# Hybrid mLSTM and Hyena block with a Strassen-type MLP

A Trainium2 kernel in Tile, and a series of changes to it. Each change is traced through the code, then its result is given.

The kernel normalises the input and projects it on PE, with each fp32 operand split into a rounded high part and a low remainder. It then runs a Hyena long convolution and a four-head chunked mLSTM, and joins the two in `out_proj`. The MLP forms each block product from seven smaller products in `up_step`, in the order 1, 2, 6, 5, 7, 4, 3, and the first such step is interleaved with the last rows of `out_proj`. DMA queues load and store, Activation, Pool and DVE make the splits, DVE combines PSUM banks, and intermediates pass through DRAM tiles. Tile pools with a fixed number of slots per tag, together with tracked dependencies, order the work; inside `manual_schedule` the named engines keep the written order.

## The inputs

The reference program's inputs, by name, type and shape:

~~~text
x: float32 [1, 2048, 1024]
norm_mix_pre: float32 [1024]
norm_mix_post: float32 [1024]
norm_mlp_pre: float32 [1024]
norm_mlp_post: float32 [1024]
w_in: float32 [1024, 3600]
b_gates: float32 [16]
conv_w: float32 [3, 2560]
conv_b: float32 [2560]
mlstm_norm_w: float32 [512]
hyena_norm_w: float32 [512]
filt_w1: float32 [33, 64]
filt_b1: float32 [64]
filt_w2: float32 [64, 64]
filt_b2: float32 [64]
filt_w3: float32 [64, 64]
filt_b3: float32 [64]
filt_w4: float32 [64, 2048]
filt_freq: float32 [3, 64]
filt_bias: float32 [2, 512]
w_out: float32 [1024, 1024]
w_mlp_in: float32 [1024, 4096]
w_mlp_out: float32 [4096, 1024]
~~~

## The kernel

This version passes the check below. Parts that the changes do not touch are left out, as marked.

~~~python
import math
from contextlib import ExitStack
import numpy as np
import concourse.bass as bass
from concourse import mybir
F32 = mybir.dt.float32
F32R = mybir.dt.float32r
AF = mybir.ActivationFunctionType
ALU = mybir.AluOpType
AX = mybir.AxisListType
PSUM = bass.MemoryType.PSUM
DRAM = bass.MemoryType.DRAM
S = 2048
D = 1024
DFF = 4096
NIN = 3600
EPS = 1e-6
KSCALE = 128.0 ** -0.5
MAGIC = 12582912.0
TWO_PI = 6.283185005187988
BIG = 1e30
SPLIT = {"w4", "s1k"}
def _round_f32r(x):
    u = np.ascontiguousarray(x, dtype=np.float32).view(np.uint32).astype(np.uint64)
    u = (u + 0x7FF + ((u >> 12) & 1)) & 0xFFFFF000
    return u.astype(np.uint32).view(np.float32)
# ... lines 27 to 120 left out
class Builder:
    def __init__(self, nc, tc, io, out):
        self.nc, self.tc, self.io, self.out = nc, tc, io, out
        self.pe, self.dve, self.act, self.pool = nc.tensor, nc.vector, nc.scalar, nc.gpsimd
    def mm3(self, ps, w, x, first, last):
# ... lines 126 to 131 left out
        pe.matmul(ps, w[0], x[0], start=False, stop=last)
    def split(self, hi, lo, src, eng_lo=None, eng_hi=None):
        eng_hi = eng_hi or self.act
        if eng_hi is self.act:
            self.act.copy(hi, src)
        else:
            eng_hi.tensor_copy(hi, src)
        (eng_lo or self.dve).tensor_tensor(lo, src, hi.bitcast(F32), ALU.subtract)
    def operand(self, wk, src, name, bufs, eng_lo=None, eng_hi=None, tags=None):
# ... lines 141 to 143 left out
        hi, lo = (wk.tile(list(src.shape), F32R, tag=t, name=t, bufs=n) for t, n in zip(tags, bufs))
        self.split(hi, lo, src, eng_lo, eng_hi)
        return hi, lo
    def stage_const(self, wk, name, src, shape, bufs):
        parts = name in SPLIT
        t = wk.tile(shape + [256 if parts else 128], F32R if parts else F32, tag="c" + name, name="c" + name, bufs=bufs)
# ... lines 150 to 154 left out
    def loaded(self, wk, src, shape, tag, bufs):
        t = wk.tile(shape, F32, tag=tag, name=tag, bufs=bufs)
        self.load(t, src)
        return t
    def parts(self, wk, src, tag, bufs, eng_hi=None, eng_lo=None):
        hi, lo = (wk.tile(list(src.shape), F32R, tag=tag, name=tag, bufs=bufs) for _ in range(2))
        self.split(hi, lo, src, eng_lo, eng_hi)
        return hi, lo
    @staticmethod
    def pick(name, c):
        return (c[:, 0:128], c[:, 128:256]) if name in SPLIT else c
    @staticmethod
    def skew(n, lag, early, late, cost=1.0):
        held = {}
        for i in range(n + lag):
# ... lines 170 to 186 left out
    def load(self, out, in_):
        self.nc.sync.dma_start(out, in_)
    def store(self, out, in_):
        self.nc.scalar.dma_start(out, in_)
    def rstd(self, pool, ss, n, w, tag):
        sd = pool.tile([128, w], F32, tag=tag + "_sd", name=tag + "_sd")
        self.act.activation(sd, ss, AF.Sqrt, scale=1.0 / n, bias=self.eps)
        r = pool.tile([128, w], F32, tag=tag + "_r", name=tag + "_r")
        self.dve.reciprocal(r, sd)
        return r
    def build(self):
        tc, nc = self.tc, self.nc
        with ExitStack() as c:
            cp = c.enter_context(tc.tile_pool(name="cp", bufs=1))
            dr = c.enter_context(tc.tile_pool(name="dr", bufs=1, space=DRAM))
            self.cp = cp
            self.eps = cp.tile([128, 1], F32, name="eps")
            nc.vector.memset(self.eps, EPS)
            self.eye = cp.tile([128, 128], F32, name="eye")
            self.load(self.eye, self.io["c_eye"])
            self.small = [cp.tile(shape, F32, name=name) for name, shape in (
                ("st", [128, 2]), ("ms", [128, 2]), ("sr", [8, 16, 2]), ("mr", [8, 17]), ("gm", [128, 1]), ("dc", [128, 1]))]
            self.cp_bg = cp.tile([128, 16], F32, name="bg")
            self.cw = cp.tile([128, 20, 4], F32, name="cw")
            self.nw = cp.tile([128, 8], F32, name="nw")
            dt = self.dt = lambda shape, name, dtype=F32: dr.tile(shape, dtype, name=name)
# ... lines 213 to 215 left out
            self.vo = dt([S, 1024], "vo")
            self.mrow = dt([128, 128], "mrow")
            self.irow = dt([128, 128], "irow")
            self.ym = dt([S, 512], "ym")
            self.x1 = dt([16, 128, D], "x1")
# ... lines 221 to 223 left out
            hp = hs.enter_context(tc.tile_pool(name="hp", bufs=1))
            self.hn = [[hp.tile([128, 8, 512], F32R, name=f"hn{b}{e}") for e in range(2)] for b in range(4)]
            with ExitStack() as c2:
                self.pw = pj.enter_context(tc.tile_pool(name="pwk", bufs=2))
                self.pp = pj.enter_context(tc.tile_pool(name="pps", bufs=4, space=PSUM))
# ... lines 229 to 233 left out
                self.drive(work, (1.55 * n for n in self.filters(c2, consts)))
            self.gates_done = False
            gp = c.enter_context(tc.tile_pool(name="gp", bufs=1, side="right"))
            self.qt = gp.tile([128, 4, 128], F32, name="qt")
            self.decay = gp.tile([128, 128], F32, name="decay")
            self.nw1 = gp.tile([128, 8], F32, name="nw1")
            self.yw = gp.tile([128, 8], F32, name="yw")
            self.s1i = gp.tile([128, 2, 128], F32, name="s1i")
            hy, early, late, ms = (c.enter_context(ExitStack()) for _ in range(4))
            for i, n in enumerate(("mlstm_norm_w", "hyena_norm_w")):
                self.load(self.yw[:, 4 * i:4 * i + 4], self.io[n].rearrange("(k p) -> p k", p=128))
            self.load(self.nw1, self.io["norm_mlp_pre"].rearrange("(k p) -> p k", p=128))
            hyp = (hy.enter_context(tc.tile_pool(name="hwk", bufs=2, side="right", reuse_waits="tile")),
                   hy.enter_context(tc.tile_pool(name="hps", bufs=3, space=PSUM, side="right")))
            with tc.manual_schedule():
                self.drive(work, self.long_conv(hyp, hy, early))
                for _ in work:
                    pass
            pj.close()
            hs.close()
            op = self.op = late.enter_context(tc.tile_pool(name="opre", bufs=1, side="right"))
            self.ahead = {k: op.tile([128, D], F32, name=f"wf{k}") for k in range(4, 8)}
            self.ahead["gate", 0] = op.tile([128, 2, 512], F32, name="rd0"), op.tile([128, 512], F32, name="xg0")
            self.ahead["y"] = [op.tile([128, 4, 128], F32R, name=f"y0{e}") for e in range(2)]
            self.mtail = late.enter_context(tc.tile_pool(name="mtail", bufs=2, side="right"))
            self.mwk = ms.enter_context(tc.tile_pool(name="mwk", bufs=2))
            self.mps = ms.enter_context(tc.tile_pool(name="mps", bufs=5, space=PSUM))
            self.mlstm()
            ms.close()
            self.mpk.close()
            self.h1p = c.enter_context(tc.tile_pool(name="h1p", bufs=2, space=PSUM))
            oc = ExitStack()
            self.hq = c.enter_context(tc.tile_pool(name="hmq", bufs=1))
            self.hm_pool = {i: self.hq for i in range(3, 8)}
            out = self.out_proj(oc)
            for _ in range(6):
                next(out)
            late.close()
            early.close()
            hp = c.enter_context(tc.tile_pool(name="hmp", bufs=1, side="right"))
            self.hm_pool.update({i: hp for i in (1, 2)})
            self.hm = {}
            self.cb = c.enter_context(tc.tile_pool(name="cb", bufs=1, side="right"))
            for _ in out:
                pass
            self.mlp()
    def project(self):
        values = self.values_project()
        yield from self.convolved([*range(8, 20), *range(8)], values)
        yield from values
    def long_conv(self, pools, hy, early):
        yield from self.hyena(pools)
        hy.close()
        self.mearly = early.enter_context(self.tc.tile_pool(name="mearly", bufs=1, side="right"))
        self.mpk = early.enter_context(ExitStack())
        self.mps0 = self.mpk.enter_context(self.tc.tile_pool(name="mps0", bufs=1, space=PSUM, side="right"))
        self.mh = [{} for _ in range(4)]
        self.head_loads(0, "kvq")
        yield 14.0
        while not self.gates_done:
            yield 1.0
        for g in (0, 3, 1, 2):
            self.turned(0, g)
            yield 2.5
    def filters(self, c, consts):
        tc = self.tc
        kp = c.enter_context(tc.tile_pool(name="kp", bufs=1, side="right"))
        wk = c.enter_context(tc.tile_pool(name="kwk", bufs=2, side="right"))
        ps = c.enter_context(tc.tile_pool(name="kps", bufs=2, space=PSUM, side="right"))
        yield from self.filter_net(kp, wk, ps, consts)
        yield from self.filter_spectra(kp, wk, ps, c.enter_context(tc.tile_pool(name="kmps", bufs=1, space=PSUM, side="right")))
    def filter_loads(self, c):
        tc, io, pool = self.tc, self.io, self.pool
        kp = c.enter_context(tc.tile_pool(name="kc", bufs=1, side="right"))
        w1 = kp.tile([66, 128], F32, name="w1")
        w23 = kp.tile([128, 2, 128], F32, name="w23")
        pool.memset(w1, 0.0)
        pool.memset(w23, 0.0)
        bf = kp.tile([128, 6], F32, name="bf")
        for i in range(2):
            o = 64 * i
            self.load(w1[33 * i:33 * i + 33, o:o + 64], io["filt_w1"])
            self.load(w23[o:o + 64, 0, o:o + 64], io["filt_w2"])
            self.load(w23[o:o + 64, 1, o:o + 64], io["filt_w3"])
            self.load(bf[o:o + 64, 3:6], io["filt_freq"].rearrange("n f -> f n"))
            for n in range(3):
                self.load(bf[o:o + 64, n:n + 1], io[f"filt_b{n + 1}"].unsqueeze(1))
        return w1, w23, bf
    def filter_net(self, kp, wk, ps, consts):
        io = self.io
        pe, dve, act, pool = self.pe, self.dve, self.act, self.pool
        w1, w23, bf = consts
        dve.tensor_scalar(bf[:, 3:6], bf[:, 3:6], 1.0 / (2.0 * math.pi), None, ALU.mult)
        hid = self.hid = kp.tile([128, S], F32, name="hid")
        for n in range(3):
            w = w1 if n == 0 else w23[:, n - 1, :]
            for q in range(4):
                cs = slice(q * 512, q * 512 + 512)
                rows = 66 if n == 0 else 128
                if n == 0:
                    self.load(hid[0:66, cs], io["c_z"][:, cs])
                pt = ps.tile([128, 512], F32, tag="k", name="pt")
                pe.matmul(pt, w, hid[0:rows, cs], start=True, stop=True)
                yv = wk.tile([128, 512], F32, tag="his1k", name="yv")
                dve.tensor_scalar(yv, pt, bf[:, n:n + 1], bf[:, 3 + n:4 + n], ALU.add, ALU.mult)
                kv = wk.tile([128, 512], F32, tag="ew", name="kv")
# ... lines 340 to 344 left out
    def filter_spectra(self, kp, wk, ps, ps2):
        io, hid = self.io, self.hid
        pe, dve, act, pool = self.pe, self.dve, self.act, self.pool
        w4f = wk.tile([128, 1024], F32, name="w4f", tag="kst")
# ... lines 349 to 351 left out
        delta = kp.tile([128, 512], F32, name="delta")
        self.load(delta, io["c_delta"][0].partition_broadcast(128))
        tcol = kp.tile([128, 32], F32, name="tcol")
# ... lines 355 to 358 left out
        NB = 3
        lt = [[kp.tile([128, 2, 64], F32R if parts else F32, name=f"lt{i}{e}") for e in range(1 + parts)]
# ... lines 361 to 364 left out
        def filt(i):
            g, o = divmod(i, 2)
            lg = lt[g % NB]
            if o == 0:
# ... lines 369 to 376 left out
                ew[g] = wk.tile([128, 512], F32, tag="ew", name="ew")
                act.activation(ew[g], delta, AF.Exp, scale=tcol[:, g:g + 1])
            lw = tuple(e.rearrange("p b a -> p (b a)") for e in lg)
            pt = ps.tile([128, 512], F32, tag="k", name="pt")
# ... lines 381 to 385 left out
            kt = wk.tile([128, 512], F32, tag="kt", name="kt", bufs=1)
            dve.tensor_tensor(kt, pt, ew[g], ALU.mult)
            if g == 0:
                fb = wk.tile([1, 512], F32, tag="ew", name="fb")
# ... lines 390 to 392 left out
        def spread(i, x):
            g, o = divmod(i, 2)
            p2 = ps2.tile([128, 512], F32, tag="k2", name="p2")
            self.mm3(p2, s1k, x, True, True)
            if o == 0:
                ew["st"] = wk.tile([128, 2, 512], F32, tag="kst", name="kst", bufs=2)
# ... lines 399 to 404 left out
    def norm_tile(self, wk, xt, wb, tag, bufs=2):
        ss = wk.tile([128, 1], F32, tag=tag + "ss", name="ss")
        xn = wk.tile([128, D], F32, tag=tag + "xn", name="xn", bufs=bufs)
# ... lines 408 to 411 left out
    def transpose_split(self, ps, xn, hi, lo, c0, tag="tp", bufs=2):
        for half in range(2):
            pt = ps.tile([128, 512], F32, tag=tag, name="ptp", bufs=bufs).rearrange("p (q c) -> p q c", q=4)
# ... lines 415 to 420 left out
    def normalise(self, c, conv):
        tc, io = self.tc, self.io
        act, dve = self.act, self.dve
        wk = c.enter_context(tc.tile_pool(name="nwk", bufs=2))
        ps = c.enter_context(tc.tile_pool(name="nps", bufs=3, space=PSUM, side="right"))
        xs = {}
        def fetch(t):
            xs[t] = wk.tile([128, D], F32, tag="xt", name="xt", bufs=4)
            self.load(xs[t], io["x"][0, 128 * t:128 * t + 128, :])
# ... lines 430 to 432 left out
        for p in range(9):
# ... lines 434 to 437 left out
            if p < 8:
# ... lines 439 to 441 left out
                ss = wk.tile([128, 2], F32, tag="ss", name="ss")
                for i in range(2):
                    junk = wk.tile([128, D], F32, tag="junk", name="junk", bufs=1)
# ... lines 445 to 457 left out
    def in_weights(self, c0, n):
        wv = self.io["w_in"].rearrange("(k p) c -> p k c", p=128)
        nk = min(8, 520 // n)
        def fetch(q):
            raw = self.pw.tile([128, 520], F32, tag="wf", name="wf")[:, 0:nk * n].rearrange("p (k c) -> p k c", k=nk)
            self.load(raw, wv[:, nk * q:nk * q + nk, c0:c0 + n])
            return raw, self.nw[:, nk * q:nk * q + nk]
        def chunk(fetched):
            raw, nw = fetched
            self.pool.tensor_tensor(raw, raw, nw.unsqueeze(2).to_broadcast([128, nk, n]), ALU.mult)
            w = [self.pw.tile([128, 520], F32R, tag=f"w{e}", name=f"w{e}", bufs=4)[:, 0:nk * n]
# ... lines 469 to 473 left out
    def row_block(chunks, k):
        nk = 8 // len(chunks)
        return tuple(e[:, k % nk, :] for e in chunks[k // nk])
    def hn_tile(self, t, k):
        return tuple(e[:, k, 128 * (t % 4):128 * (t % 4) + 128] for e in self.hn[t // 4])
    def convolved(self, cts, then):
# ... lines 480 to 482 left out
        fetched, weights, pts, ys, sts = {}, {}, {}, {}, {}
        def ahead(c, step):
            if c >= len(cts):
                next(then)
# ... lines 487 to 492 left out
        def of(i):
            return cts[i // 4], i % 4
        def block(i, ks):
            ct, b = of(i)
            if ks[0] == 0:
                pts[i] = self.pp.tile([128, 512], F32, tag="pp", name="pt")
            for k in ks:
                self.mm3(pts[i], self.row_block(weights[i // 4], k), (hn[b][0][:, k, :], hn[b][1][:, k, :]), k == 0, k == 7)
        def centre(i):
            ct, b = of(i)
            yc = ys[i] = wk.tile([128, 512], F32, tag="yc", name="yc", bufs=4)
            act.activation(yc, pts[i], AF.Identity, scale=cw[:, ct, 1:2], bias=cw[:, ct, 3:4])
        def sides(i):
            (ct, b), pt, yc = of(i), pts[i], ys[i]
            def add(y, at, p, src, w):
                dve.scalar_tensor_tensor(y[:, at], p[:, src], cw[:, ct, w:w + 1], y[:, at], ALU.mult, ALU.add)
# ... lines 509 to 515 left out
        def gated(i):
            if of(i)[0] < 8:
                act.activation(ys[i], ys[i], AF.Silu)
        def turn(i):
# ... lines 520 to 522 left out
            pt = sts[i] = self.pp.tile([128, 4, 128], F32, tag="ptt", name="ptt", bufs=1)
            for q in range(4):
                pe.transpose(pt[:, q, :], ys[i][:, 128 * q:128 * q + 128], self.eye)
        def stored(i):
# ... lines 527 to 531 left out
            st = wk.tile([128, 520], F32, tag="vst", name="vst")[:, 0:512].rearrange("p (q c) -> p q c", q=4)
# ... lines 533 to 563 left out
    def values_project(self):
        wk, act, dve, N = self.pw, self.act, self.dve, 260
        raws, chunks, pts, sts = {}, {}, {}, {}
        def fetch(g, q):
            raws[g, q] = self.in_weights(2560 + N * g, N)[0](q)
        def chunk(g, q):
            chunks[g, q] = self.in_weights(2560 + N * g, N)[1](raws.pop((g, q)))
# ... lines 571 to 584 left out
        self.gtile = wk.tile([128, 512], F32, tag="yc", name="gtile", bufs=4)
        self.gin = self.gtile[:, 0:256].rearrange("p (k c) -> p k c", k=2)
        gates = self.gates()
        def width(g):
            return 244 if g == 3 else N
        def block(g, t, ks):
            if ks[0] == 0:
                pts[g, t] = self.pp.tile([128, 512], F32, tag="pp", name="pt")[:, 0:N]
            for k in ks:
                self.mm3(pts[g, t], self.hn_tile(t, k), self.row_block([chunks[g, q] for q in range(4)], k), k == 0, k == 7)
        def outputs(g, t):
            pt, n = pts.pop((g, t)), width(g)
            if t % 2 == 0:
                sts[g, t // 2] = wk.tile([128, 520], F32, tag="vst", name="vst").rearrange("p (u c) -> p u c", u=2)
# ... lines 599 to 643 left out
    def gates(self):
# ... lines 645 to 650 left out
        for _ in range(3):
            t = self.pw.tile([128, 512], F32, tag="yc", name="gt", bufs=4)
# ... lines 653 to 655 left out
        def bank():
            return self.pp.tile([128, 512], F32, tag="pp", name="pg").rearrange("p (q c) -> p q c", q=4)
# ... lines 658 to 682 left out
        dve.tensor_tensor(st[:, 1:2], bc[:, 127:128], cm[:, 127:128], ALU.add)
        self.store(st_d, st)
        yield
        yield
# ... lines 687 to 690 left out
        for i in range(2):
            self.store(m_d[i], mr[:, i:i + 16])
        yield
        yield
        for i in range(2):
            self.load(ms[:, i:i + 1], m_d[i].rearrange("a c -> (a c)").unsqueeze(1))
        yield
        tmp, quant = rc, (r, e, u, l1)
        dve.tensor_scalar(mt, cm, ms[:, 0:1], None, ALU.max)
        act.activation(e, mt, AF.Exp, scale=-1.0, bias=ms[:, 0:1])
        dve.tensor_tensor(tmp, bc, mt, ALU.add)
        act.activation(u, tmp, AF.Exp, scale=-1.0)
        dve.tensor_tensor(gm, bc[:, 127:128], ms[:, 1:2], ALU.subtract)
        act.activation(l1, r, AF.Exp, bias=gm)
        dve.tensor_scalar(l1, l1, KSCALE, None, ALU.mult)
        act.activation(dc, gm, AF.Exp, bias=ms[:, 0:1])
        self.store(de_d, dc)
        yield
        yield
        self.load(self.decay, de_d.rearrange("a b -> (a b)").partition_broadcast(128))
        nat = (li, lf, ones, bc, cm)
        for i in range(5):
            pt = bank()[:, 0, :]
            pe.matmul(pt, quant[i] if i < 4 else mt, permt, start=True, stop=True)
            dve.tensor_copy(nat[i], pt)
            yield
        pt = bank()
        for i in range(4):
            pe.matmul(pt[:, i, 0:64], rev, nat[i][:, 64:128], start=True, stop=True)
            dve.tensor_copy(self.qt[:, i, 0:64], nat[i][:, 0:64])
        dve.tensor_copy(self.qt[:, :, 64:128], pt[:, :, 0:64])
        yield
        pt = bank()[:, 0, :]
        pe.matmul(pt[:, 0:64], rev, cm[:, 64:128], start=True, stop=True)
        dve.tensor_copy(cm[:, 64:128], pt[:, 0:64])
        yield
        for src, tmp, dst in ((cm, mt, self.mrow), (self.qt[:, 1, :], e, self.irow)):
            pt = bank()[:, 0, :]
            pe.transpose(pt, src, self.eye)
            dve.tensor_copy(tmp, pt)
            self.store(dst, tmp)
            yield
        self.gates_done = True
    def mlstm(self):
        LAG, AHEAD = 5, 10
        LOADS = {1: "v1", 5: "q1", 9: "k2", 14: "v2", 19: "q2", 32: "k3", 32 + LAG: "v3", 40: "q3"}
        self.later = []
        for ready in range(AHEAD // 4):
            self.weights(0, ready)
        ready += 1
        self.head_loads(1, "k")
        for step in range(15):
            self.state_step(0, step)
        for n in range(64 + LAG):
            self.now = n
            h, ch = divmod(n, 16)
            while ready < 16 and ready <= (n + AHEAD) // 4:
                self.weights(*divmod(ready, 4))
                ready += 1
            steps = [s for s in (2 * ch - 16, 2 * ch - 15) if h < 3 and 0 <= s < 15]
            if n < 64:
                if steps:
                    self.state_step(h + 1, steps[0])
                self.scores(h, ch)
                if h < 3 and 6 <= ch < 10:
                    self.turned(h + 1, (0, 3, 1, 2)[ch - 6])
            if LAG <= n:
                self.values(*divmod(n - LAG, 16))
            if len(steps) > 1:
                self.state_step(h + 1, steps[1])
            if n in LOADS:
                self.head_loads(int(LOADS[n][1]), LOADS[n][0])
            if 50 <= n < 60:
                self.loads_ahead(n - 50)
            if n in (61, 64, 64 + LAG - 1):
                self.first_gate((61, 64, 64 + LAG - 1).index(n))
            self.issue(n)
        for n in range(64 + LAG, 64 + LAG + 5):
            self.issue(n)
# ... lines 770 to 774 left out
    def head_loads(self, h, which):
        wk, m = self.mwk if h else self.mearly, self.mh[h]
        if "k" in which:
            m["k"] = wk.tile([128, S], F32, tag="k", name="k")
            self.load(m["k"], self.qk[1][h])
        if "v" in which:
            v = m["v"] = wk.tile([128, 16, 129], F32, tag="v", name="v")
            self.load(v[:, :, 0:128], self.vo[:, 128 * h:128 * h + 128].rearrange("(c p) d -> p c d", p=128))
            self.pool.memset(v[:, :, 128:129], 1.0)
        if "q" in which:
            m["q"] = wk.tile([128, S], F32, tag="q", name="q")
            self.load(m["q"], self.qk[0][h])
    def turned(self, h, g):
        m, wk = self.mh[h], self.mearly
        pt = self.mps0.tile([128, 512], F32, tag="kt", name="ptk").rearrange("p (c e) -> p c e", c=4)
# ... lines 790 to 792 left out
        kw = [wk.tile([128, 4, 128], F32, tag=f"kw{d}", name=f"kw{d}", bufs=4) for d in range(2)]
# ... lines 794 to 799 left out
    def state_step(self, h, step):
        m, wk, pool = self.mh[h], self.mwk, self.pool
        if step == 0:
            m["st"] = [wk.tile([128, 16, 129], F32, tag=f"st{d}", name=f"st{d}") for d in range(2)]
# ... lines 804 to 806 left out
        pv = self.mps.tile([128, 512], F32, tag="m", name="pv")[:, 0:258].rearrange("p (d e) -> p d e", d=2)
# ... lines 808 to 816 left out
    def weights(self, h, g):
        m, wk, pool = self.mh[h], self.mwk, self.pool
        mb = m["mb", g] = wk.tile([128, 2, 4, 128], F32, tag="mb", name="mb", bufs=4)
        qs = m["qs", g] = wk.tile([128, 2, 512], F32, tag="qs", name="qs", bufs=5)
# ... lines 821 to 825 left out
        def queries():
            for d, eng in enumerate((pool, pool)):
                eng.tensor_tensor(qs[:, d], qs[:, d], m["q"][:, 512 * g:512 * g + 512], ALU.mult)
        self.later.append((16 * h + 4 * g - 1, queries))
    def scores(self, h, ch):
        m, wk, pe, act = self.mh[h], self.mwk, self.pe, self.act
        g, i = divmod(ch, 4)
        if i == 0:
            m["S"] = self.mps0.tile([128, 4, 128], F32, tag="s", name="pS", bufs=2)
# ... lines 835 to 840 left out
        if i == 3:
            pm = m["pm", g] = wk.tile([128, 2, 4, 128], F32, tag="pm", name="pm")
            self.dve.scalar_tensor_tensor(pm, pS.unsqueeze(1).to_broadcast([128, 2, 4, 128]), KSCALE, mb,
                                          ALU.mult, ALU.mult)
    def values(self, h, ch):
        m, pe, act, dve, pool = self.mh[h], self.pe, self.act, self.dve, self.pool
        g, i = divmod(ch, 4)
        if i == 0:
            m["hs"] = self.mtail.tile([128, 4, 128], F32, tag="ht", name="ht", bufs=3)
        hs, pm, qs = m["hs"], m["pm", g], m["qs", g]
        pa = self.mps.tile([128, 512], F32, tag="m", name="pa")[:, 0:258].rearrange("p (d e) -> p d e", d=2)
# ... lines 852 to 854 left out
        den = self.mtail.tile([128, 2], F32, tag="den", name="den", bufs=3)
        ex = self.qt[:, 2, :].rearrange("p (d r) -> p r d", d=2)[:, 16 * h + ch, :]
        def denominators():
            dve.scalar_tensor_tensor(den, pa[:, :, 128], -1.0, ex, ALU.mult, ALU.max)
            dve.tensor_tensor(den, pa[:, :, 128], den, ALU.max)
            dve.reciprocal(den, den)
        def first():
            act.activation(hs[:, i, :], pa[:, 0, 0:128], AF.Copy, scale=den[:, 0:1])
        def quotients():
            dve.scalar_tensor_tensor(hs[:, i, :], pa[:, 1, 0:128], den[:, 1:2], hs[:, i, :], ALU.mult, ALU.add)
        def stored():
            self.store(self.ym[:, 128 * h:128 * h + 128].rearrange("(c p) d -> p c d", p=128)[:, 4 * g:4 * g + 4], hs)
        work = [denominators, first, quotients] + ([None, stored] if i == 3 else [])
        self.later += [(self.now + t, f) for t, f in enumerate(work) if f]
    def hyena(self, pools):
# ... lines 870 to 874 left out
        def raw(src):
            t = wk.tile([128, 512], F32R, tag="raw", name="raw", bufs=6)
            self.load(t.bitcast(F32), src)
            return t
        def parts(raw, low=None, eng=pool):
            hi = wk.tile([128, 512], F32R, tag="hi", name="hi", bufs=4)
# ... lines 881 to 883 left out
        def cols():
            return wk.tile([128, 256], F32R, tag="c", name="c", bufs=4)
# ... lines 886 to 890 left out
        def bank(name):
            return ps.tile([128, 512], F32, tag="h", name=name)
        def pair():
            return wk.tile([128, 2, 512], F32, tag="st", name="st", bufs=2)
        def short(dtype=F32):
            return wk.tile([128, 512], dtype, tag="z", name="z", bufs=4)
# ... lines 897 to 917 left out
        for o in range(2):
            kd, rd, c2, ci, kk, zz, pu = ({} for _ in range(7))
            def kernel_loads(j):
                c2[j] = wk.tile([128, 128], F32, tag="cr", name="cr", bufs=2)
                self.load(c2[j], io["c_s2"][j])
                kd[j] = raw(self.dk[j][:, o])
            def data_loads(j):
                rd[j] = raw(d1[o][j])
# ... lines 926 to 961 left out
            for j in range(34):
# ... lines 963 to 968 left out
                if j >= 2:
# ... lines 970 to 972 left out
                    pi = self.pp.tile([128, 512], F32, tag="ptt", name="pi", bufs=1)
# ... lines 974 to 985 left out
                if j < 31 or j == 31:
                    ci[j] = wk.tile([128, 128], F32, tag="ci", name="ci", bufs=3)
# ... lines 988 to 996 left out
            def gate_loads(h):
                x[h] = [raw(d2[o][2 * h + r]) for r in range(2)]
                xg[h] = raw(self.tile_rows(1, h))
            def operand(h, r):
                if h < 16:
                    y.setdefault(h, []).append(parts(x[h][r], eng=(pool, dve)[r]))
# ... lines 1003 to 1031 left out
    def post(self, wk, src, wb, tmp, res, tag, eng):
        ss = wk.tile([128, 2], F32, tag=tag + "ss", name="pss")
        for e in range(2):
            junk = wk.tile([128, 512], F32, tag="junk", name="junk", bufs=1) if tmp[e] is src[e] else tmp[e]
            self.act.activation(junk, src[e], AF.Square, accum_out=ss[:, e:e + 1])
        s1 = wk.tile([128, 1], F32, tag=tag + "s1", name="ps1")
# ... lines 1038 to 1043 left out
    def rows(self, ap, h):
        return ap.rearrange("(a h b) c -> h a b c", a=32, h=16)[h]
    def tile_rows(self, i, h):
        return self.vp[i][h].rearrange("(b a) c -> a b c", a=32)
    def gate_loads(self, h, rd, xg):
        self.load(rd, self.d2[2 * h:2 * h + 2].rearrange("r p c -> p r c"))
        self.load(xg, self.tile_rows(2, h))
# ... lines 1051 to 1065 left out
    def gated(self, wk, py, rd, xg, zt):
        for r in range(2):
            self.pe.matmul(py, self.s1i[:, r], rd[:, r, :], start=r == 0, stop=r == 1)
        self.dve.tensor_tensor(zt, py, xg, ALU.mult)
    def group_norm(self, wk, y, tmp, n):
        self.act.activation(tmp, y, AF.Square)
        ss = wk.tile([128, 512 // n], F32, tag=f"ss{n}", name="gss")
# ... lines 1073 to 1081 left out
    def first_gate(self, step):
        (rd, xg), y = self.ahead["gate", 0], self.ahead["y"]
        if step == 0:
            self.gated(self.op, self.mps.tile([128, 512], F32, tag="m", name="py"), rd, xg, xg)
        elif step == 1:
            self.group_norm(self.op, xg, rd[:, 0, :], 64)
        else:
            self.turn_split(self.mps.tile([128, 512], F32, tag="m", name="pty"), xg, y)
    def out_proj(self, c):
# ... lines 1091 to 1093 left out
        wl = c.enter_context(tc.tile_pool(name="owl", bufs=2))
        gc = ExitStack()
        wk = gc.enter_context(tc.tile_pool(name="owk", bufs=2))
        ps = c.enter_context(tc.tile_pool(name="opt", bufs=3, space=PSUM, side="right"))
        pp = c.enter_context(tc.tile_pool(name="opo", bufs=3, space=PSUM, side="right"))
        wos = {j: [wp.tile([128, 2, D], F32R, tag=f"hm{i}{e}", name=f"wo{e}") for e in range(2)]
               for j, i in ((2, 6), (3, 5), (0, 7), (1, 4))}
        wo = [[wos[k // 2][e][:, k % 2, :] for k in range(8)] for e in range(2)]
        wb = wp.tile([128, D], F32, tag="wb", name="wbo")
        ss1 = wp.tile([128, 16], F32, name="ss1")
        r1 = wp.tile([128, 16], F32, name="r1")
        yw, ahead = self.yw, self.ahead
        def scratch(name):
            return wk.tile([128, D], F32, tag="x1", name=name, bufs=3)
# ... lines 1108 to 1111 left out
        def gate(h):
            if h == 1:
                rd, xg = ahead.pop(("gate", 1))
            else:
                rd = scratch("rd").rearrange("p (r c) -> p r c", r=2)
                xg = wk.tile([128, 512], F32, tag="xg", name="xg", bufs=2)
                self.gate_loads(h, rd, xg)
            zt = wk.tile([128, 512], F32, tag="yz", name="yz")
            self.gated(wk, ps.tile([128, 512], F32, tag="tp", name="py", bufs=3), rd, xg, zt)
# ... lines 1121 to 1123 left out
        def turned(src, i, g):
            if i not in ty:
                ty[i] = wp.tile([128, 4, 4, 128], F32R, tag=f"hm3{i % 2}", name="yt")
            y = [ty[i][:, 2 * g + e] for e in range(2)]
            self.turn_split(ps.tile([128, 512], F32, tag="tp", name="ptp", bufs=3), src, y)
            return y
        def mixed(h):
            yt = wk.tile([128, 512], F32, tag="ym", name="ymt")
            ot = wk.tile([128, 512], F32, tag="xg", name="ot", bufs=2)
# ... lines 1133 to 1137 left out
        def part(po, e, y, k0):
            cs = slice(512 * e, 512 * e + 512)
            for k in range(4):
                self.mm3(po[e], (y[0][:, k, :], y[1][:, k, :]), (wo[0][k0 + k][:, cs], wo[1][k0 + k][:, cs]),
                         k0 == 4 and k == 0, k0 == 0 and k == 3)
        def banks():
            return [pp.tile([128, 512], F32, tag="po", name=f"po{e}", bufs=3) for e in range(2)]
        def finish(h, po):
            xt = wl.tile([128, D], F32, tag="xt", name="xt")
            self.load(xt, self.rows(io["x"][0], h))
            x1 = wl.tile([128, D], F32, tag="xo", name="xo", bufs=3)
            self.post(wl, po, wb, (x1[:, 0:512], x1[:, 512:1024]), xt, "po", dve if h == 15 else pool)
            self.store(self.x1[h], xt)
            return x1, xt
        def normed(h, x1, xt):
            act.activation(x1, xt, AF.Square, accum_out=ss1[:, h:h + 1])
            act.activation(ss1[:, h:h + 1], ss1[:, h:h + 1], AF.Sqrt, scale=1.0 / D, bias=self.eps)
            dve.reciprocal(r1[:, h:h + 1], ss1[:, h:h + 1])
            dve.tensor_scalar(x1, xt, r1[:, h:h + 1], None, ALU.mult)
            return x1
        def turn_out(h, xn):
            xv = xn.rearrange("p (k c) -> p k c", k=8)
            for half in range(2):
                ks = slice(4 * half, 4 * half + 4)
                pt = ps.tile([128, 512], F32, tag="tp", name="pto", bufs=3).rearrange("p (q c) -> p q c", q=4)
# ... lines 1163 to 1166 left out
            def out(i, src):
                self.store(self.ht[h // 8, i - 1][:, :, 128 * t:128 * t + 128], src)
# ... lines 1169 to 1175 left out
            ta, tb = (self.cb.tile([128, 2, 4, 128], F32, tag="cb", name="tb", bufs=9) for _ in range(2))
# ... lines 1177 to 1194 left out
        pos[1] = [pp.tile([128, 512], F32, tag="po", name="po0", bufs=3), self.h1p.tile([128, 512], F32, tag="h1", name="po1")]
# ... lines 1196 to 1205 left out
        for i in range(18):
            with tc.manual_schedule(engines={mybir.EngineType.PE,mybir.EngineType.DVE,mybir.EngineType.Activation}):
                if i == 0:
# ... lines 1209 to 1212 left out
                    ys[2] = mixed(2)
                elif i + 2 < 16:
                    ys[i + 2] = mixed(i + 2)
                if 0 < i < 15:
# ... lines 1217 to 1235 left out
                elif i == 15:
                    step = self.first_step(c, pp)
                    next(step)
                    part(pos[i], 1, ym[i], 0)
                    next(step)
                    rows = finish(i, pos.pop(i))
                    next(step)
                    xns[i] = normed(i, *rows)
                else:
                    next(step)
# ... lines 1246 to 1251 left out
    def part_tile(self, shape):
        return self.cb.tile(shape, F32R, tag="cb", name="cb", bufs=9)
    def hm_tile(self, i, e, shape=(128, 4, 512), dtype=F32R):
        return self.hm_pool[i].tile(list(shape), dtype, tag=f"hm{i}{e}", name=f"hm{i}{e}")
    def up_weights(self, s, raw, s12, pieces=False):
        act, pool = self.act, self.pool
        w1v = self.io["w_mlp_in"].rearrange("(h k p) f -> h p k f", p=128, h=2)
        for h in range(2):
            self.load(raw[h], w1v[h][:, :, 256 * s:256 * s + 256])
        yield
        a11, a21, a12, a22 = (raw[h][:, :, 128 * f:128 * f + 128] for h in range(2) for f in range(2))
        cbs, cs = [], []
        pool.tensor_tensor(s12[:, 0], a21, a22, ALU.add)
        pool.tensor_tensor(a21, a11, a21, ALU.subtract)
        for h in range(2):
            cbs.append([self.part_tile([128, 4, 256]) for _ in range(2)])
            self.split(*cbs[h], raw[h], pool)
            if pieces:
                yield
        pool.tensor_tensor(s12[:, 1], s12[:, 0], a11, ALU.subtract)
        cs = [self.part_tile([128, 2, 4, 128]) for _ in range(2)]
        self.split(*cs, s12, pool)
        pool.tensor_tensor(a12, a12, s12[:, 1], ALU.subtract)
        c4 = self.part_tile([128, 2, 4, 128])
        self.split(c4[:, 0], c4[:, 1], a12, pool)
        def of(i, k):
            if i == 3:
                return c4[:, 0, k, :], c4[:, 1, k, :]
            if i in (5, 6):
                return tuple(t[:, i - 5, k, :] for t in cs)
            h, f = {1: (0, 0), 7: (0, 1), 2: (1, 0), 4: (1, 1)}[i]
            return tuple(t[:, k, 128 * f:128 * f + 128] for t in cbs[h])
        yield of
    def right_load(self, half, i):
        hi, lo = self.hm[i] = [self.hm_tile(i, e) for e in range(2)]
        for q in range(2):
            self.load(lo[:, 2 * q:2 * q + 2, :].bitcast(F32), self.ht[half, i - 1][:, 2 * q:2 * q + 2, :])
    def right_split(self, i, eng=None):
        hi, lo = self.hm[i]
        for q in range(2):
            h, t = (e[:, 2 * q:2 * q + 2, :] for e in (hi, lo))
            self.split(h, t, t.bitcast(F32), eng if q else None)
    def first_operands(self, scratch):
        for i in (1, 2):
            self.right_load(0, i)
        yield
        self.right_split(1, self.pool)
        yield
        self.right_split(2, self.pool)
        raw = [scratch("wr").rearrange("p (k f) -> p k f", k=4) for _ in range(2)]
        g = self.up_weights(0, raw, scratch("ws").rearrange("p (i k f) -> p i k f", i=2, k=4))
        next(g)
        yield
        self.w1_first = next(g)
        yield
    def first_step(self, c, pp):
        wk = c.enter_context(self.tc.tile_pool(name="m0", bufs=1))
        count = [0]
        def tile(shape, tag):
            return wk.tile(list(shape), F32, tag=tag, name="m0", bufs={"g": 3, "s": 1, "r": 3}[tag])
        def bank():
            count[0] += 1
            if count[0] in (1, 2, 4, 5):
                return self.h1p.tile([128, 512], F32, tag="h1", name="pm")
            return pp.tile([128, 512], F32, tag="po", name="pm", bufs=3)
        for i in (6, 5):
            self.right_load(0, i)
        nxt = self.up_weights(1, [tile((128, 4, 256), "r") for _ in range(2)], tile((128, 2, 4, 128), "r"), True)
        next(nxt)
        yield
        for i in (7, 4, 3):
            self.right_load(0, i)
        products = self.up_step(0, self.w1_first, lambda: tile((128, 2, 512), "g"), lambda: tile((128, 512), "s"), bank,
                                lambda i: None)
        next(products)
        next(products)
        self.right_split(6, self.pool)
        yield
        self.right_split(5, self.pool)
        next(products)
        next(nxt)
        yield
        self.right_split(7)
        next(products)
        self.right_split(4)
        next(products)
        next(nxt)
        self.right_split(3)
        next(products)
        yield
        for _ in products:
            pass
        self.w1 = next(nxt)
        yield
    def mlp(self):
        tc, io = self.tc, self.io
        pe, dve, act, pool = self.pe, self.dve, self.act, self.pool
        with ExitStack() as c:
            mk = self.mk = c.enter_context(tc.tile_pool(name="mmk", bufs=1, reuse_waits="tile"))
            self.mwp = c.enter_context(tc.tile_pool(name="mwp", bufs=2))
            ps = c.enter_context(tc.tile_pool(name="mlps", bufs=2, space=PSUM, side="right", reuse_waits="tile"))
            self.wb2 = self.hq.tile([128, D], F32, tag="wb", name="wb2")
            self.load(self.wb2, io["norm_mlp_post"].partition_broadcast(128))
            count = [0]
            def ring(shape, lane, dtype=F32):
                return mk.tile(list(shape), dtype, tag="ma" if lane else "mb", name="m", bufs=6 if lane else 6)
            def bank(i):
                return (self.h1p, ps, ps, ps)[i].tile([128, 512], F32, tag=("h1", "y", "z", "w")[i], name="pm", bufs=2)
            self.bk = 0
            def next_bank():
                self.bk = (self.bk + 1) % 4
                return bank(self.bk)
            down = self.down(ring, next_bank)
            self.up(ring, next_bank, down)
            for _ in down:
                pass
    def up(self, ring, next_bank, down):
        pe, dve, act, pool = self.pe, self.dve, self.act, self.pool
        n = 32
        def weights(s):
            raw = [ring((128, 4, 256), 1) for _ in range(2)]
            g = self.up_weights(s % 16, raw, ring((128, 2, 4, 128), 1))
            next(g)
            return g
        def then(i):
            nonlocal nxt, w1
            if i == 2:
                if s + 1 < n:
                    w1 = next(nxt)
                if s + 2 < n:
                    nxt = weights(s + 2)
            if s == 15:
                self.right_load(1, i)
                loaded.append(i)
            if len(loaded) > (2 if s == 15 else 0):
                j = loaded.pop(0)
# ... lines 1388 to 1392 left out
        for s in range(1, n):
            for _ in self.up_step(s, w1, lambda: ring((128, 2, 512), 0),
                                  lambda: self.mk.tile([128, 512], F32, tag="mc", name="m4"), next_bank, then):
                pass
    def up_step(self, s, w, pair, single, next_bank, then):
        pe, dve, act, pool = self.pe, self.dve, self.act, self.pool
        ga = self.ga[s % 16, s // 16]
        gt = [pair() for _ in range(2)]
        (c11, c12), (c21, c22) = [[t[:, b] for b in range(2)] for t in gt]
        def add(dst, a, b):
            dve.tensor_tensor(dst, a, b, ALU.add)
        def square(g):
            act.activation(g, g, AF.Relu)
            act.activation(g, g, AF.Square)
        for i in (1, 2, 6, 5, 7, 4, 3):
            pt = next_bank()
            hi, lo = self.hm[i]
            for k in range(4):
                self.mm3(pt, w(i, k), (hi[:, k, :], lo[:, k, :]), k == 0, k == 3)
            if i == 1:
                act.copy(c11, pt)
            elif i == 2:
                p2 = pt
            elif i == 6:
                add(c22, pt, c11)
                add(c11, p2, c11)
                square(c11)
            elif i == 5:
                add(c12, pt, c22)
                p5 = pt
            elif i == 7:
                add(c21, pt, c22)
                add(c22, p5, c21)
                square(c22)
            elif i == 4:
                add(c21, pt, c21)
                square(c21)
                self.store(ga[:, 2:4, :], gt[1])
            else:
                add(c12, pt, c12)
                square(c12)
                st, s4 = pair(), single()
                add(st[:, 0], c12, c22)
                dve.tensor_tensor(c12, c11, c12, ALU.subtract)
                dve.tensor_tensor(st[:, 1], st[:, 0], c11, ALU.subtract)
                dve.tensor_tensor(s4, c21, st[:, 1], ALU.subtract)
                self.store(ga[:, 0:2, :], gt[0])
                self.store(ga[:, 4:6, :], st)
                self.store(ga[:, 6, :], s4)
            then(i)
            yield
    def down(self, ring, next_bank):
# ... lines 1445 to 1450 left out
        FETCH, PREP, LAST = 5, 2, 4
        N = len(steps)
# ... lines 1453 to 1502 left out
        X, Y, Z, W = ([self.hm_tile(i, e, (128, 4, 512), F32) for e in range(2)] for i in (6, 5, 7, 4))
        def add(dst, a, b):
            dve.tensor_tensor(dst, a, b, ALU.add)
        def ending(i, h, t, pt):
# ... lines 1507 to 1521 left out
            else:
                add(z, pt, z)
        def products(n, ts):
            i, hs, s = steps[n]
            a, b = parts[n]
# ... lines 1527 to 1535 left out
        junk = self.mk.tile([128, 512], F32, tag="mc", name="junk")
        xts = {}
        def at(n, f):
            later.setdefault(min(n, N), []).append(f)
# ... lines 1540 to 1544 left out
        def row(r, m):
            h, t, b = r // 8, r % 8 // 2, r % 2
            c = [q[h][:, t, :] for q in ((X, Z), (W, Y))[b]]
            ss = self.mwp.tile([128, 2], F32, tag="foss", name="foss", bufs=8)
# ... lines 1549 to 1558 left out
            def root():
                dve.tensor_tensor(ss[:, 0:1], ss[:, 0:1], ss[:, 1:2], ALU.add)
                own.append(self.rstd(self.mwp, ss[:, 0:1], D, 1, "fo"))
            def sums():
                for e in range(2):
                    cs = slice(512 * e, 512 * e + 512)
                    dve.scalar_tensor_tensor(xts[r][:, cs], own[0] if last and e else c[e], own[-1], xts[r][:, cs],
                                             ALU.mult, ALU.add)
            def store():
                (self.load if last else self.store)(self.rows(self.out[0], r), xts[r])
            if last:
# ... lines 1570 to 1609 left out
_INS = ["x", "norm_mix_pre", "norm_mix_post", "norm_mlp_pre", "norm_mlp_post", "w_in", "b_gates", "conv_w", "conv_b",
        "mlstm_norm_w", "hyena_norm_w", "filt_w1", "filt_b1", "filt_w2", "filt_b2", "filt_w3", "filt_b3", "filt_w4",
        "filt_freq", "filt_bias", "w_out", "w_mlp_in", "w_mlp_out"]
def kernel(**inputs):
# ... lines 1614 to 1620 left out
    for name, a in host.items():
        full = f"in_{name}_dram"
        arrays[full] = a
        io[name] = nc.dram_tensor(full, a.shape, mybir.dt.from_np(a.dtype), kind="ExternalInput").ap()
    out = nc.dram_tensor("out_0_dram", (1, S, D), F32, kind="ExternalOutput").ap()
# ... lines 1626 to 1630 left out
~~~

## The check

Each version is built for the chip and then run in the instruction-level simulator with its race detector on. The run must end, and the outputs must be finite and agree with the reference within bounds. A version can fail by a data race (a PSUM bank conflict among them), a semaphore race, a deadlock, NaN or inf, wrong values, a read of memory that it has not written, or a refusal by the build. The simulator fills memory that was never written with NaN and refuses most reads of bytes that still belong to an earlier tile. Tile gives a tile its slot at its first write; tiles of one tag take their slots in the order in which the code first writes them, while other ready work may be reordered; a deadlock over slots is found when the kernel is built.

## Change 1, to the kernel above

~~~diff
--- before.py
+++ after.py
@@ -256,7 +256,7 @@
             self.ahead["gate", 0] = op.tile([128, 2, 512], F32, name="rd0"), op.tile([128, 512], F32, name="xg0")
             self.ahead["y"] = [op.tile([128, 4, 128], F32R, name=f"y0{e}") for e in range(2)]
             self.mtail = late.enter_context(tc.tile_pool(name="mtail", bufs=2, side="right"))
-            self.mwk = ms.enter_context(tc.tile_pool(name="mwk", bufs=2))
+            self.mwk = ms.enter_context(tc.tile_pool(name="mwk", bufs=2, reuse_waits="tile"))
             self.mps = ms.enter_context(tc.tile_pool(name="mps", bufs=5, space=PSUM))
             self.mlstm()
             ms.close()
@@ -724,12 +724,11 @@
         pe.matmul(pt[:, 0:64], rev, cm[:, 64:128], start=True, stop=True)
         dve.tensor_copy(cm[:, 64:128], pt[:, 0:64])
         yield
-        for src, tmp, dst in ((cm, mt, self.mrow), (self.qt[:, 1, :], e, self.irow)):
-            pt = bank()[:, 0, :]
-            pe.transpose(pt, src, self.eye)
-            dve.tensor_copy(tmp, pt)
-            self.store(dst, tmp)
-            yield
+        pt = bank()[:, 0, :]
+        pe.transpose(pt, cm, self.eye)
+        dve.tensor_copy(mt, pt)
+        self.store(self.mrow, mt)
+        yield
         self.gates_done = True
     def mlstm(self):
         LAG, AHEAD = 5, 10
~~~

The change gives the mwk pool reuse_waits="tile" and replaces the closing loop of gates with the cm transpose alone, so the transpose of self.qt[:, 1, :] and its store to self.irow go. Two things are to be checked: whether every DRAM row that the mLSTM code reads is still written first, and whether each mwk tile still waits for all accesses to its slot's earlier tile.

`quant` is `(r, e, u, l1)`, so `self.qt[:, 1, :]` holds e with the position in a chunk on partitions and 128 columns for direction, head and chunk. The removed pass transposed it into rows and stored it, which filled `self.irow`; the DRAM tile itself is still made by `self.irow = dt([128, 128], "irow")`. `weights` is untouched: it makes `qs` as [128, 2, 512], and `queries` multiplies that in place by `m["q"]`, whose positions run along the free axis. Its factor is thus e in rows, 2 directions of 4 chunks of 128 positions, alike on every partition. `qt` has e in columns and `mrow` carries cm, so the source is irow, which is now read unwritten.

In mwk, `qs` has `bufs=5`. Group j+5 is made in iteration 4j+10, while `values` uses group j up to 4j+8. A slot passes on at the earlier tile's release, which depends on all its accessors, so this place holds.

What fails is irow: its bytes are NaN, and the query factors are read from them.

Verdict: it produces NaN or inf.

Result: the version produced NaN or inf.

~~~text
NonfiniteError: irow_81 has 131072 nan elements, 100%
~~~

## Change 2, to the kernel above

~~~diff
--- before.py
+++ after.py
@@ -1237,12 +1237,17 @@
                     step = self.first_step(c, pp)
                     next(step)
                     part(pos[i], 1, ym[i], 0)
-                    next(step)
+                    for _ in range(4):
+                        next(step)
                     rows = finish(i, pos.pop(i))
                     next(step)
                     xns[i] = normed(i, *rows)
+                elif i == 16:
+                    next(step)
+                    next(step)
                 else:
-                    next(step)
+                    for _ in step:
+                        pass
             if 10 < i < 15:
                 next(staged)
             if i == 14:
@@ -1253,26 +1258,23 @@
         return self.cb.tile(shape, F32R, tag="cb", name="cb", bufs=9)
     def hm_tile(self, i, e, shape=(128, 4, 512), dtype=F32R):
         return self.hm_pool[i].tile(list(shape), dtype, tag=f"hm{i}{e}", name=f"hm{i}{e}")
-    def up_weights(self, s, raw, s12, pieces=False):
+    def up_weights(self, s, raw, s12):
         act, pool = self.act, self.pool
         w1v = self.io["w_mlp_in"].rearrange("(h k p) f -> h p k f", p=128, h=2)
         for h in range(2):
             self.load(raw[h], w1v[h][:, :, 256 * s:256 * s + 256])
         yield
         a11, a21, a12, a22 = (raw[h][:, :, 128 * f:128 * f + 128] for h in range(2) for f in range(2))
-        cbs, cs = [], []
+        cbs = [[self.part_tile([128, 4, 256]) for _ in range(2)] for _ in range(2)]
+        cs = [self.part_tile([128, 2, 4, 128]) for _ in range(2)]
+        c4 = self.part_tile([128, 2, 4, 128])
         pool.tensor_tensor(s12[:, 0], a21, a22, ALU.add)
         pool.tensor_tensor(a21, a11, a21, ALU.subtract)
-        for h in range(2):
-            cbs.append([self.part_tile([128, 4, 256]) for _ in range(2)])
-            self.split(*cbs[h], raw[h], pool)
-            if pieces:
-                yield
+        self.split(*cbs[0], raw[0], pool)
+        self.split(*cbs[1], raw[1], pool)
         pool.tensor_tensor(s12[:, 1], s12[:, 0], a11, ALU.subtract)
-        cs = [self.part_tile([128, 2, 4, 128]) for _ in range(2)]
         self.split(*cs, s12, pool)
         pool.tensor_tensor(a12, a12, s12[:, 1], ALU.subtract)
-        c4 = self.part_tile([128, 2, 4, 128])
         self.split(c4[:, 0], c4[:, 1], a12, pool)
         def of(i, k):
             if i == 3:
@@ -1316,7 +1318,7 @@
             return pp.tile([128, 512], F32, tag="po", name="pm", bufs=3)
         for i in (6, 5):
             self.right_load(0, i)
-        nxt = self.up_weights(1, [tile((128, 4, 256), "r") for _ in range(2)], tile((128, 2, 4, 128), "r"), True)
+        nxt = self.up_weights(1, [tile((128, 4, 256), "r") for _ in range(2)], tile((128, 2, 4, 128), "r"))
         next(nxt)
         yield
         for i in (7, 4, 3):
@@ -1324,25 +1326,24 @@
         products = self.up_step(0, self.w1_first, lambda: tile((128, 2, 512), "g"), lambda: tile((128, 512), "s"), bank,
                                 lambda i: None)
         next(products)
+        yield
         next(products)
+        yield
         self.right_split(6, self.pool)
         yield
         self.right_split(5, self.pool)
         next(products)
-        next(nxt)
-        yield
+        self.w1 = next(nxt)
         self.right_split(7)
+        yield
         next(products)
         self.right_split(4)
+        yield
         next(products)
-        next(nxt)
         self.right_split(3)
-        next(products)
         yield
         for _ in products:
-            pass
-        self.w1 = next(nxt)
-        yield
+            yield
     def mlp(self):
         tc, io = self.tc, self.io
         pe, dve, act, pool = self.pe, self.dve, self.act, self.pool
~~~

The change makes up_weights one piece, adds yields to first_step, builds self.w1 before right_split(7), and takes more steps before finish(15) and at iterations 16 and 17. Two things are to be checked: whether up_weights(1) gets its cb slots without waiting on work ordered behind it, and whether the po bank for product 6 is free before finish(15) reads pos[15].

Tag `cb` has `bufs=9`. `self.w1_first` holds seven: four cbs, two cs, one c4. `self.w1 = next(nxt)` now writes seven more in one go, after product 6 and ahead of `self.right_split(7)`. The new cbs[0] takes the two free slots. The new cbs[1] takes the old cs pair after product 5, which of the right operands needs only the already split hm[5]. The fifth tile, cs high, is written by `self.act.copy(hi, src)` and meets nine held slots: four old cbs, old c4, four new cbs. The earliest of these to go is old cbs[0], after product 7. Product 7 reads hm[7], whose high part is an Activation copy in `right_split(7)`, behind the waiting copy, and `manual_schedule` names Activation, so the order stands. The copy waits for product 7, and product 7 for a copy behind it.

The `po` tag has three slots and a row's `banks` take two. Counts 1 and 2 go to `h1`; product 6, count 3, takes the third, so it needs no read by `finish(15)`. That place holds, but the squares of `finish(15)` on Activation also stand behind the stuck copy.

Verdict: it deadlocks.

Result: the version deadlocked.

~~~text
DeadlockException: Deadlock detected!
Tile wb2_14572 (needed by I-14573, InstDMACopy from kernel.py::188) is waiting for a slot of tag 'wb' of pool 'hmq' (bufs=1); all of that tag's slots are held by wbo_12125.
Tile cb_14394 (needed by I-14404, InstTensorCopy from kernel.py::136) is waiting for a slot of tag 'cb' (without tag= or offset=, a tile's tag is its name) of pool 'cb' (bufs=9); all of that tag's slots are held by cb_14213, cb_14214, cb_14215, cb_14216, cb_14219, cb_14390, cb_14391, cb_14392, cb_14393.
Tile hm11_16598 (needed by I-16599, InstDMACopy from kernel.py::188) is waiting for a slot of tag 'hm11' (without tag= or offset=, a tile's tag is its name) of pool 'hmp' (bufs=1); all of that tag's slots are held by hm11_13815.
[cut]
~~~

## Change 3, to the kernel above

~~~diff
--- before.py
+++ after.py
@@ -1241,8 +1241,12 @@
                     rows = finish(i, pos.pop(i))
                     next(step)
                     xns[i] = normed(i, *rows)
+                elif i == 16:
+                    next(step)
+                    next(step)
                 else:
-                    next(step)
+                    for _ in step:
+                        pass
             if 10 < i < 15:
                 next(staged)
             if i == 14:
@@ -1253,26 +1257,23 @@
         return self.cb.tile(shape, F32R, tag="cb", name="cb", bufs=9)
     def hm_tile(self, i, e, shape=(128, 4, 512), dtype=F32R):
         return self.hm_pool[i].tile(list(shape), dtype, tag=f"hm{i}{e}", name=f"hm{i}{e}")
-    def up_weights(self, s, raw, s12, pieces=False):
+    def up_weights(self, s, raw, s12):
         act, pool = self.act, self.pool
         w1v = self.io["w_mlp_in"].rearrange("(h k p) f -> h p k f", p=128, h=2)
         for h in range(2):
             self.load(raw[h], w1v[h][:, :, 256 * s:256 * s + 256])
         yield
         a11, a21, a12, a22 = (raw[h][:, :, 128 * f:128 * f + 128] for h in range(2) for f in range(2))
-        cbs, cs = [], []
+        cbs = [[self.part_tile([128, 4, 256]) for _ in range(2)] for _ in range(2)]
+        cs = [self.part_tile([128, 2, 4, 128]) for _ in range(2)]
+        c4 = self.part_tile([128, 2, 4, 128])
         pool.tensor_tensor(s12[:, 0], a21, a22, ALU.add)
         pool.tensor_tensor(a21, a11, a21, ALU.subtract)
-        for h in range(2):
-            cbs.append([self.part_tile([128, 4, 256]) for _ in range(2)])
-            self.split(*cbs[h], raw[h], pool)
-            if pieces:
-                yield
+        self.split(*cbs[0], raw[0], pool)
+        self.split(*cbs[1], raw[1], pool)
         pool.tensor_tensor(s12[:, 1], s12[:, 0], a11, ALU.subtract)
-        cs = [self.part_tile([128, 2, 4, 128]) for _ in range(2)]
         self.split(*cs, s12, pool)
         pool.tensor_tensor(a12, a12, s12[:, 1], ALU.subtract)
-        c4 = self.part_tile([128, 2, 4, 128])
         self.split(c4[:, 0], c4[:, 1], a12, pool)
         def of(i, k):
             if i == 3:
@@ -1316,7 +1317,7 @@
             return pp.tile([128, 512], F32, tag="po", name="pm", bufs=3)
         for i in (6, 5):
             self.right_load(0, i)
-        nxt = self.up_weights(1, [tile((128, 4, 256), "r") for _ in range(2)], tile((128, 2, 4, 128), "r"), True)
+        nxt = self.up_weights(1, [tile((128, 4, 256), "r") for _ in range(2)], tile((128, 2, 4, 128), "r"))
         next(nxt)
         yield
         for i in (7, 4, 3):
@@ -1324,25 +1325,24 @@
         products = self.up_step(0, self.w1_first, lambda: tile((128, 2, 512), "g"), lambda: tile((128, 512), "s"), bank,
                                 lambda i: None)
         next(products)
+        yield
         next(products)
+        yield
         self.right_split(6, self.pool)
         yield
         self.right_split(5, self.pool)
         next(products)
-        next(nxt)
-        yield
+        self.w1 = next(nxt)
         self.right_split(7)
+        yield
         next(products)
         self.right_split(4)
+        yield
         next(products)
-        next(nxt)
         self.right_split(3)
-        next(products)
         yield
         for _ in products:
-            pass
-        self.w1 = next(nxt)
-        yield
+            yield
     def mlp(self):
         tc, io = self.tc, self.io
         pe, dve, act, pool = self.pe, self.dve, self.act, self.pool
~~~

The change makes up_weights one piece, adds yields to first_step, builds self.w1 before right_split(7), and takes two steps at iteration 16 and the rest at 17. Two things are to be checked: whether all seven products of up_step(0) follow the splits they read, and whether the Activation copies of up_weights(1) get cb slots without waiting on products ordered behind them.

`up_step` yields products in the order 1, 2, 6, 5, 7, 4, 3. hm[1] and hm[2] are split in `first_operands`. `right_split(6, self.pool)` and `right_split(5, self.pool)` come before the third product, `right_split(7)` before the fourth, `right_split(4)` before the fifth, `right_split(3)` before the last two. `for _ in step` runs the generator out. Every product follows its split in the code.

Tag `cb` has nine slots, and `self.w1_first` holds seven: four cbs, two cs, one c4. `self.w1 = next(nxt)` writes seven more between product 6 and `self.right_split(7)`. Two go to the free slots. Two go to the old cs pair once product 5 has run, which of the right operands needs only hm[5]. The new cs high part, by `self.act.copy(hi, src)`, then faces four old cbs, old c4 and four new cbs: nine.

Old cbs[0] would be released first, by product 7. Product 7 needs the Activation copy of hm[7] in `right_split(7)`. `manual_schedule` keeps Activation in written order, so that copy stands behind the one waiting for the slot. The circle is closed and neither can issue.

Verdict: it deadlocks.

Result: the version deadlocked.

~~~text
DeadlockException: Deadlock detected!
Tile hm11_16598 (needed by I-16599, InstDMACopy from kernel.py::188) is waiting for a slot of tag 'hm11' (without tag= or offset=, a tile's tag is its name) of pool 'hmp' (bufs=1); all of that tag's slots are held by hm11_13815.
Tile hm21_16639 (needed by I-16640, InstDMACopy from kernel.py::188) is waiting for a slot of tag 'hm21' (without tag= or offset=, a tile's tag is its name) of pool 'hmp' (bufs=1); all of that tag's slots are held by hm21_13819.
Tile cb_14432 (needed by I-14442, InstTensorCopy from kernel.py::136) is waiting for a slot of tag 'cb' (without tag= or offset=, a tile's tag is its name) of pool 'cb' (bufs=9); all of that tag's slots are held by cb_14213, cb_14214, cb_14215, cb_14216, cb_14219, cb_14428, cb_14429, cb_14430, cb_14431.
[cut]
~~~

## Change 4, to the kernel above

~~~diff
--- before.py
+++ after.py
@@ -1237,7 +1237,8 @@
                     step = self.first_step(c, pp)
                     next(step)
                     part(pos[i], 1, ym[i], 0)
-                    next(step)
+                    for _ in range(4):
+                        next(step)
                     rows = finish(i, pos.pop(i))
                     next(step)
                     xns[i] = normed(i, *rows)
@@ -1253,26 +1254,23 @@
         return self.cb.tile(shape, F32R, tag="cb", name="cb", bufs=9)
     def hm_tile(self, i, e, shape=(128, 4, 512), dtype=F32R):
         return self.hm_pool[i].tile(list(shape), dtype, tag=f"hm{i}{e}", name=f"hm{i}{e}")
-    def up_weights(self, s, raw, s12, pieces=False):
+    def up_weights(self, s, raw, s12):
         act, pool = self.act, self.pool
         w1v = self.io["w_mlp_in"].rearrange("(h k p) f -> h p k f", p=128, h=2)
         for h in range(2):
             self.load(raw[h], w1v[h][:, :, 256 * s:256 * s + 256])
         yield
         a11, a21, a12, a22 = (raw[h][:, :, 128 * f:128 * f + 128] for h in range(2) for f in range(2))
-        cbs, cs = [], []
+        cbs = [[self.part_tile([128, 4, 256]) for _ in range(2)] for _ in range(2)]
+        cs = [self.part_tile([128, 2, 4, 128]) for _ in range(2)]
+        c4 = self.part_tile([128, 2, 4, 128])
         pool.tensor_tensor(s12[:, 0], a21, a22, ALU.add)
         pool.tensor_tensor(a21, a11, a21, ALU.subtract)
-        for h in range(2):
-            cbs.append([self.part_tile([128, 4, 256]) for _ in range(2)])
-            self.split(*cbs[h], raw[h], pool)
-            if pieces:
-                yield
+        self.split(*cbs[0], raw[0], pool)
+        self.split(*cbs[1], raw[1], pool)
         pool.tensor_tensor(s12[:, 1], s12[:, 0], a11, ALU.subtract)
-        cs = [self.part_tile([128, 2, 4, 128]) for _ in range(2)]
         self.split(*cs, s12, pool)
         pool.tensor_tensor(a12, a12, s12[:, 1], ALU.subtract)
-        c4 = self.part_tile([128, 2, 4, 128])
         self.split(c4[:, 0], c4[:, 1], a12, pool)
         def of(i, k):
             if i == 3:
@@ -1316,7 +1314,7 @@
             return pp.tile([128, 512], F32, tag="po", name="pm", bufs=3)
         for i in (6, 5):
             self.right_load(0, i)
-        nxt = self.up_weights(1, [tile((128, 4, 256), "r") for _ in range(2)], tile((128, 2, 4, 128), "r"), True)
+        nxt = self.up_weights(1, [tile((128, 4, 256), "r") for _ in range(2)], tile((128, 2, 4, 128), "r"))
         next(nxt)
         yield
         for i in (7, 4, 3):
@@ -1324,25 +1322,24 @@
         products = self.up_step(0, self.w1_first, lambda: tile((128, 2, 512), "g"), lambda: tile((128, 512), "s"), bank,
                                 lambda i: None)
         next(products)
+        yield
         next(products)
+        yield
         self.right_split(6, self.pool)
         yield
         self.right_split(5, self.pool)
         next(products)
-        next(nxt)
-        yield
+        self.w1 = next(nxt)
         self.right_split(7)
+        yield
         next(products)
         self.right_split(4)
+        yield
         next(products)
-        next(nxt)
         self.right_split(3)
-        next(products)
         yield
         for _ in products:
-            pass
-        self.w1 = next(nxt)
-        yield
+            yield
     def mlp(self):
         tc, io = self.tc, self.io
         pe, dve, act, pool = self.pe, self.dve, self.act, self.pool
~~~

The change makes up_weights one piece, adds yields to first_step, builds self.w1 before right_split(7), and takes four steps before finish(15), leaving one step each at iterations 16 and 17. Two things are to be checked: whether those steps reach the last product of up_step(0) and its stores to self.ga, and whether up_weights(1) gets cb slots without waiting on work ordered behind it.

`first_step` now has nine yields, the last two from `for _ in products`. Its callers take 1, then 4, then 1 at iteration 15, and one each at 16 and 17: eight. The eighth yield follows product 4, so product 3 is never traced, nor are `self.store(ga[:, 0:2, :], gt[0])` and the stores to `ga[:, 4:6, :]` and `ga[:, 6, :]`. Part of `self.ga[0, 0]` stays unwritten, a fault that only a run would meet; slots are settled earlier, at the build.

Tag `cb` has nine slots and `self.w1_first` fills seven. Old c4, with no product left to read it, is released after its own split, and the old cs pair after product 5. With two free slots that makes five, which the four new cbs and cs high use up. The sixth tile, cs low on Pool, waits for old cbs[0], released by product 7. Product 7 needs the Activation copy of hm[7] in `right_split(7)`. Ahead of it, in the order `manual_schedule` keeps, stands the copy into the new c4, the seventh `cb` tile, which cannot be first written before the sixth. The circle is closed.

Verdict: it deadlocks.

Result: the version deadlocked.

~~~text
DeadlockException: Deadlock detected!
Tile wb2_14547 (needed by I-14548, InstDMACopy from kernel.py::188) is waiting for a slot of tag 'wb' of pool 'hmq' (bufs=1); all of that tag's slots are held by wbo_12125.
Tile cb_14395 (needed by I-14405, InstTensorTensor from kernel.py::139) is waiting for a slot of tag 'cb' (without tag= or offset=, a tile's tag is its name) of pool 'cb' (bufs=9); all of that tag's slots are held by cb_14213, cb_14214, cb_14215, cb_14216, cb_14390, cb_14391, cb_14392, cb_14393, cb_14394.
Tile hm11_16573 (needed by I-16574, InstDMACopy from kernel.py::188) is waiting for a slot of tag 'hm11' (without tag= or offset=, a tile's tag is its name) of pool 'hmp' (bufs=1); all of that tag's slots are held by hm11_13815.
[cut]
~~~
